# A change to a kernel

A Trainium2 kernel in Tile. Each change is traced through the code before it is run; then its result is given, and at the end why.

## The inputs

From the reference program:

~~~python
D_MODEL = 1024
BATCH = 1
SEQ = 256
DEPTH = 1
GRID_W = 64
CTX_LEN = 256
RET_HEADS = 8
RET_QK_DIM = 128
RET_V_DIM = 256
RET_QK = RET_HEADS * RET_QK_DIM
RET_V = RET_HEADS * RET_V_DIM
RET_CHUNK = 128
ROPE_BASE = 10000.0
CONV_DIM = D_MODEL
CONV_WIDTH = 31
N_BRANCHES = 2
N_GROUPS = 4
EXPERTS_PER_GROUP = 8
N_EXPERTS = N_GROUPS * EXPERTS_PER_GROUP
EXPERT_TOP_K = 2
EXPERT_FF = 512
LN_EPS = 1e-5
ALPHA = (2.0 * DEPTH) ** 0.25
BETA = (8.0 * DEPTH) ** -0.25
Q_OFF = 0
K_OFF = Q_OFF + RET_QK
V_OFF = K_OFF + RET_QK
G_OFF = V_OFF + RET_V
GLU_OFF = G_OFF + RET_V
GATE_OFF = GLU_OFF + 2 * CONV_DIM
IN_COLS = GATE_OFF + N_BRANCHES * D_MODEL
kernel_name = 'hybrid_retention_conformer_hmoe_block'
~~~

The reference program's inputs, by name, type and shape:

~~~text
x: float32 [1, 256, 1024]
c: float32 [1, 1024]
ctx: float32 [1, 256, 1024]
c_ctx: float32 [1024]
w_ada: float32 [1, 1024, 6144]
b_ada: float32 [1, 6144]
w_in: float32 [1, 1024, 10240]
b_in: float32 [1, 10240]
ret_decay_fwd: float32 [1, 8]
ret_decay_bwd: float32 [1, 8]
w_ret_out: float32 [1, 2048, 1024]
conv_dw: float32 [1, 31, 1024]
conv_dw_b: float32 [1, 1024]
conv_ln_g: float32 [1, 1024]
conv_ln_b: float32 [1, 1024]
w_conv_out: float32 [1, 1024, 1024]
b_conv_out: float32 [1, 1024]
w_mix_out: float32 [1, 1024, 1024]
b_mix_out: float32 [1, 1024]
ln1_g: float32 [1, 1024]
ln1_b: float32 [1, 1024]
w_router_grp: float32 [1, 1024, 4]
b_router_grp: float32 [1, 4]
w_router_exp: float32 [1, 1024, 32]
b_router_exp: float32 [1, 32]
w_exp_gate: float32 [1, 32, 1024, 512]
w_exp_up: float32 [1, 32, 1024, 512]
w_exp_down: float32 [1, 32, 512, 1024]
ln2_g: float32 [1, 1024]
ln2_b: float32 [1, 1024]
~~~

## The kernel

This version passes the check below. Parts that the changes do not touch are left out, as marked.

~~~python
import numpy as np
from contextlib import ExitStack
import concourse.bass as bass
import concourse.tile as tile
from concourse import mybir
from concourse._compat import with_exitstack
F32 = mybir.dt.float32
BF16 = mybir.dt.bfloat16
F32R = mybir.dt.float32r
I32 = mybir.dt.int32
AF = mybir.ActivationFunctionType
ALU = mybir.AluOpType
AX = mybir.AxisListType
PSUM = bass.MemoryType.PSUM
D = 1024
NT = 256
P = 128
# ... lines 18 to 20 left out
NE = 32
CAP = 64
# ... lines 23 to 38 left out
BUFS = {"W8": 4, "Q8": 3, "X8": 4, "Y8": 6, "U8": 4, "T1": 5, "b2": 2}
@with_exitstack
def tile_block(ctx, tc, a, out):
    nc = tc.nc
    V, S, G, T = nc.vector, nc.scalar, nc.gpsimd, nc.tensor
    sb = ctx.enter_context(tc.tile_pool(name="sb", bufs=1))
    dr = ctx.enter_context(tc.tile_pool(name="dr", bufs=1, space=bass.MemoryType.DRAM))
    psx = ExitStack()
    pp = psx.enter_context(tc.tile_pool(name="pp", bufs=1, space=PSUM))
# ... lines 48 to 50 left out
    def big(tag, shape, name, dt=F32):
        return sb.tile(shape, dt, tag=tag, name=name, bufs=BUFS[tag])
    def row1(name, shape=(P, NT)):
        return sb.tile(list(shape), F32, tag="T1", name=name, bufs=BUFS["T1"])
    def small(shape, name, dt=F32):
        return sb.tile([P] + list(shape), dt, name=name)
    def acc(name, shape=(P, 512)):
        return pp.tile(list(shape), F32, tag="acc", name=name, bufs=5)
    def misc(name, shape=(P, 512)):
        return pp.tile(list(shape), F32, tag="misc", name=name, bufs=3)
# ... lines 61 to 66 left out
    def bc(ap, shape):
        return ap.to_broadcast([P] + list(shape))
# ... lines 69 to 77 left out
        T.matmul(ps, st[0], mv[0], start=start, stop=False)
        T.matmul(ps, st[0], mv[1], start=False, stop=False)
        T.matmul(ps, st[1], mv[0], start=False, stop=stop)
    def keep_clock(n):
        ps = misc(f"clk{len(clk)}")
        clk.append(ps)
        for _ in range(n):
            T.matmul(ps[:, 0:P], ident, onef, start=True, stop=True)
    clk = []
    def proj_t(ps, wq, act, nk=8):
# ... lines 88 to 90 left out
    def rstd_ops(dst, var, ve, t, scale=1.0):
        ops = [lambda: V.tensor_scalar(ve, var, scale, EPS, op0=ALU.mult, op1=ALU.add),
               lambda: V.tensor_scalar(dst.bitcast(I32), ve.bitcast(I32), -0.5, float(0x5F3759DF),
                                       op0=ALU.mult, op1=ALU.add)]
        for _ in range(3):
            ops += [lambda: V.scalar_tensor_tensor(t, dst, -0.5, dst, op0=ALU.mult, op1=ALU.mult),
                    lambda: V.tensor_mul(t, t, ve),
                    lambda: V.scalar_tensor_tensor(dst, t, 1.5, dst, op0=ALU.add, op1=ALU.mult)]
        return ops
    def rstd(dst, var, n, name, fill):
        ve = sb.tile([P, n], F32, tag=f"rv{n}", name=name + "v", bufs=2)
        t = sb.tile([P, n], F32, tag=f"rt{n}", name=name + "t", bufs=2)
# ... lines 103 to 105 left out
    def load_root(name):
        root = sb.tile([P, 1], F32, tag="root", name=name, bufs=1)
        V.memset(root, 1.0)
        S.activation(root, root, AF.Sqrt)
    def rstd_pair(dst, var, name):
        ve, h, t = [sb.tile([P, 2], F32, tag=f"rp{i}", name=f"{name}_{i}", bufs=1) for i in range(3)]
        V.tensor_scalar(ve, var, EPS, None, op0=ALU.add)
        S.activation(dst, ve, AF.Sqrt)
        V.tensor_scalar(h, ve, -0.5, None, op0=ALU.mult)
# ... lines 115 to 117 left out
        V.scalar_tensor_tensor(dst, t, 1.5, dst, op0=ALU.add, op1=ALU.mult)
# ... lines 119 to 121 left out
    class Slice:
        def __init__(self, src, name):
            self.src, self.name, self.q = src, name, None
        def emit(self):
# ... lines 126 to 128 left out
            _, n1, n2 = src.shape
            q = big("Q8", [P, 2, n1, n2], self.name, F32R)
            S.activation(q[:, 0], src, AF.Copy)
            V.tensor_sub(q[:, 1], src, q[:, 0].bitcast(F32))
            self.q = (q[:, 0], q[:, 1])
    def lazy(fn, *args):
        box = []
        def get():
            if not box:
                box.append(fn(*args))
            return box[0]
        return get
    def step(mm, post=None, w=None, taps=0, wall=False):
        steps.append((mm, post, w, taps, wall))
    def pop_conv(n):
        for _ in range(min(n, len(conv_ops))):
            conv_ops.pop(0)()
# ... lines 146 to 151 left out
    def run_steps():
        for i, (mm, post, w, n, wall) in enumerate(steps):
# ... lines 154 to 168 left out
            if w is not None and side_ops:
                side_ops.pop(0)()
        steps.clear()
    ident = sb.tile([P, P], F32, name="ident")
    G.iota(ident, pattern=[[1, P]], base=0, channel_multiplier=-1, allow_small_or_imprecise_dtypes=True)
    tri = sb.tile([P, P], BF16, name="tri")
    V.tensor_scalar(tri, ident, 0.0, None, op0=ALU.is_gt)
    V.tensor_scalar(ident, ident, 0.0, None, op0=ALU.is_equal)
    V.scalar_tensor_tensor(tri, ident, float(BIG), tri, op0=ALU.mult, op1=ALU.add)
# ... lines 178 to 180 left out
    V.tensor_scalar(oner, ident, 0.0, 1.0, op0=ALU.mult, op1=ALU.add)
    onef = oner.bitcast(F32)
    zero = sb.tile([1, P], F32R, name="zero")
    V.tensor_scalar(zero, onef[0:1], 0.0, None, op0=ALU.mult)
    slot = sb.tile([P, CAP], F32, name="slot")
    G.iota(slot, pattern=[[1, CAP]], base=BIG, channel_multiplier=0, allow_small_or_imprecise_dtypes=True)
    before = sb.tile([P, 8, 8], F32, name="before")
    G.iota(before, pattern=[[-1, 8], [1, 8]], base=0, channel_multiplier=0, allow_small_or_imprecise_dtypes=True)
    V.tensor_scalar(before, before, 0.0, None, op0=ALU.is_gt)
    enum = sb.tile([P, NE], F32, name="enum")
    G.iota(enum, pattern=[[1, NE]], base=0, channel_multiplier=0, allow_small_or_imprecise_dtypes=True)
    zp = sb.tile([P, 8, NT + 2 * PAD], F32, tag="zp", name="zp", bufs=1)
# ... lines 193 to 198 left out
    for i, nm in enumerate(("ret_decay_fwd", "ret_decay_bwd")):
        gload(lgx[:, 8 * i:8 * i + 8], bass.AP(tensor=a[nm].tensor, offset=a[nm].offset, ap=[[0, P], [1, 8]]))
    def decay_rates():
        V.scalar_tensor_tensor(l1, lgx, -1.0, lgx, op0=ALU.mult, op1=ALU.max)
        S.activation(l1, l1, AF.Exp, scale=-1.0)
        V.tensor_scalar(l2, l1, 1.0, None, op0=ALU.add)
# ... lines 205 to 210 left out
        V.scalar_tensor_tensor(lg, lgx, 0.0, l1, op0=ALU.min, op1=ALU.subtract)
    pcol = sb.tile([P, 64], F32, name="pcol")
    mod = sb.tile([P, 2, 16], F32, name="mod")
    s32 = row1("s32", (P, 8, 32))
    V.memset(s32, 0.0)
    def load_cond():
        rows = row1("crow2", (16, P))
# ... lines 218 to 220 left out
        ps = misc("pps")
        T.transpose(ps[:, 0:16], rows, ident[:16, :16])
# ... lines 223 to 225 left out
    def load_params():
        rows = row1("prow", (48, P))
        load(rows[0:16], a["b_ada"][0, 0:2048].rearrange("(r c) -> r c", c=P))
        for i, nm in enumerate(("conv_dw_b", "conv_ln_g", "conv_ln_b", "b_conv_out")):
            load(rows[16 + 8 * i:24 + 8 * i], a[nm][0].rearrange("(r c) -> r c", c=P))
        return rows
    def transpose_in(src, dst, name):
        for k2 in range(4):
            ps = misc(f"{name}{k2}", (P, 2, NT))
            for kk in range(2):
                for t in range(2):
                    T.transpose(ps[:, kk, t * P:(t + 1) * P],
                                src[:, t, (2 * k2 + kk) * P:(2 * k2 + kk + 1) * P], ident)
            S.activation(dst[:, 2 * k2:2 * k2 + 2, :], ps, AF.Copy)
    def modulate(src, dst, r, k0, k1, name):
        for k in range(k0, k1):
            sh, sc = mod[:, r, k:k + 1], mod[:, r, 8 + k:9 + k]
            u = row1(f"{name}{k}")
            S.activation(dst[0][:, k, :], src[:, k, :], AF.Identity, scale=sc, bias=sh)
            if r:
                S.activation(u, src[:, k, :], AF.Identity, scale=sc, bias=sh)
            else:
                V.tensor_scalar(u, src[:, k, :], sc, sh, op0=ALU.mult, op1=ALU.add)
# ... lines 249 to 254 left out
    taps = sb.tile([P, 8, TAPS], F32, tag="wr", name="taps", bufs=1)
    xT = big("X8", [P, 8, NT], "xT")
    brow = row1("brow", (80, P))
# ... lines 258 to 266 left out
        ps, w = adas[cb], adas["w", cb, r]
# ... lines 268 to 270 left out
    def ada_row(cb):
        row = adas["r", cb] = sb.tile([P, 512], F32, tag="b2", name=f"adr{cb}", bufs=2)
        S.activation(row, adas[cb], AF.Copy)
    def ada_mod(cb):
        row = adas["r", cb]
        pt = misc(f"adt{cb}", (P, 4, P))
        for c in range(4):
            T.transpose(pt[:, c, :], row[:, c * P:(c + 1) * P], ident)
        m = mod[:, :, 4 * cb:4 * cb + 4]
        V.tensor_reduce(m.rearrange("p r c -> p c r"), pt.rearrange("p c (j r) -> p c r j", r=32)[:, :, 0:2, :],
# ... lines 281 to 287 left out
    def params():
        ps = misc("pps2")
        T.transpose(ps[:, 0:48], start["p"], ident[:48, :48])
# ... lines 291 to 295 left out
    def more_params(_):
        ps = misc("pbs")
        T.transpose(ps[:, 0:80], brow, ident[:80, :80])
        V.tensor_copy(bcol, ps[:, 0:80])
        ps = misc("pts", (P, 8, 32))
        for k in range(8):
            T.transpose(ps[:, k, 0:TAPS], crow[:, k * P:(k + 1) * P], ident[:TAPS, :TAPS])
# ... lines 303 to 320 left out
    slab = sb.tile([P, 8, NT], F32, tag="S8", name="slab", bufs=1)
    csum = slab[:, 6]
    def conv_pair(c0):
        ac = {}
        def first(ct):
            ac[ct] = slab[:, 4 + ct % 2]
            V.tensor_scalar(ac[ct], zp[:, ct, 1:1 + NT], taps[:, ct, 1:2], pcol[:, 32 + ct:33 + ct],
                            op0=ALU.mult, op1=ALU.add)
        def tap_(j, ct):
            dst = ac[ct] if j else zp[:, ct, 0:NT]
            V.scalar_tensor_tensor(dst, zp[:, ct, j:j + NT], taps[:, ct, j:j + 1], ac[ct],
                                   op0=ALU.mult, op1=ALU.add)
        pair = (c0, c0 + 1)
        conv_ops.extend(lambda ct=ct: first(ct) for ct in pair)
        for j in list(range(2, TAPS)) + [0]:
            conv_ops.extend(lambda j=j, ct=ct: tap_(j, ct) for ct in pair)
        conv_ops.append(lambda: G.tensor_add(csum, csum if c0 else zc[:, 0], zc[:, 1 if c0 == 0 else c0]))
        if c0:
            conv_ops.append(lambda: G.tensor_add(csum, csum, zc[:, c0 + 1]))
# ... lines 340 to 347 left out
    def glu(hb):
        ws = gws[hb] = [lazy(load_glu, hb, r) for r in range(2)]
        box = {}
        def mm(kq, q, between=None):
# ... lines 352 to 355 left out
            for i in range(2):
                for h in range(2):
                    if between and (i, h) in between:
                        between[(i, h)]()
                    cs = slice(256 * h + P * i, 256 * h + P * i + P)
                    for kk in range(2):
                        k = 2 * kq + kk
                        mm3(box[i][:, h], (q[0][:, kk, cs], q[1][:, kk, cs]), (ulat[0][:, k, :], ulat[1][:, k, :]),
                            False, k == 7 and h == 1)
        def post():
            for i in range(2):
                ct, ps = 2 * hb + i, box[i]
                sg = row1(f"sgz{ct}")
                S.activation(sg, ps[:, 1, :], AF.Sigmoid, bias=bcol[:, 56 + ct:57 + ct])
                V.scalar_tensor_tensor(zp[:, ct, PAD:PAD + NT], ps[:, 0, :], bcol[:, 48 + ct:49 + ct], sg,
                                       op0=ALU.add, op1=ALU.mult)
# ... lines 372 to 376 left out
        sl = gsl[hb] = [Slice(lambda kq=kq: ws[kq // 2]()[:, 2 * (kq % 2):2 * (kq % 2) + 2, :], f"qz{hb}_{kq}")
# ... lines 378 to 388 left out
    def take(g, n):
        for _ in range(n):
            next(g, None)
# ... lines 392 to 437 left out
    rope = sb.tile([P, 2, NT], F32, tag="rope", name="rope", bufs=1)
# ... lines 439 to 447 left out
    def rope_out(dst, ps, bcl, name):
        t = row1(name)
        S.activation(dst, ps, AF.Identity, bias=bcol[:, bcl:bcl + 1])
# ... lines 451 to 485 left out
    def proj_n(c0, acts, emit, name, ntap):
        ws = [lazy(load_rows, w_in, 512 * r, c0, f"{name}w{r}") for r in range(2)]
        box = {}
        def mm(kq, wq):
            if kq == 0:
                i = 2 * (len(nbias) % 2)
                nbias.append(name)
# ... lines 493 to 503 left out
        for kq in range(4):
            step(lambda q, kq=kq: mm(kq, q), post if kq == 3 else None,
                 Slice(lambda kq=kq: ws[kq // 2]()[:, 2 * (kq % 2):2 * (kq % 2) + 2, :], f"{name}q{kq}"), ntap)
# ... lines 507 to 520 left out
    def decay_a(p):
        for h in (2 * p, 2 * p + 1):
            dp = dps[h] = big("Y8", [P, 2, 4, NT], f"dp{h}")
            S.activation(dp[:, 0, 0:2], dist[:, 0], AF.Exp, scale=lg[:, h:h + 1])
            S.activation(dp[:, 1, 0:2], dist[:, 1], AF.Exp, scale=lg[:, 8 + h:9 + h])
    def decay_b(p):
        for h in (2 * p, 2 * p + 1):
            dp = dps[h]
            S.activation(dp[:, 0, 2:4], dist[:, 2], AF.Exp, scale=lg[:, h:h + 1])
            S.activation(dp[:, 1, 2:4], dist[:, 3], AF.Exp, scale=lg[:, 8 + h:9 + h])
        for h in (2 * p, 2 * p + 1):
# ... lines 532 to 534 left out
            for t in range(2):
                G.tensor_add(dp[:, 0, t, t * P:(t + 1) * P], dp[:, 0, t, t * P:(t + 1) * P], ident)
    def decay(pos_, p):
        return call(pos_, step, lambda _: decay_a(p)) + call(pos_ + 1, step, lambda _: decay_b(p))
    def scores(h):
# ... lines 540 to 547 left out
        def post():
            dp = dps[h]
            for s in range(2):
                V.scalar_tensor_tensor(dp[:, 1, 2 * s:2 * s + 2], box[s], KSCALE, dp[:, 0, 2 * s:2 * s + 2],
                                       op0=ALU.mult, op1=ALU.mult)
        step(mm, post)
    def retain(p):
# ... lines 555 to 564 left out
        def post():
            st = sb.tile([P, 4, 6], F32, tag="st", name=f"st{p}", bufs=2)
            mv = sb.tile([P, 4, 2], F32, tag="mv", name=f"mv{p}", bufs=2)
            rs = sb.tile([P, 4], F32, tag="rs", name=f"rs{p}", bufs=2)
# ... lines 569 to 573 left out
            def fill(i):
                if more:
                    more.pop(0)()
# ... lines 577 to 582 left out
            rstd(rs, mv[:, :, 1], 4, f"hn{p}", fill)
            while more:
                fill(0)
            box["n"] = mv, rs
        def post2():
            sr, (mv, rs) = srs[p], box["n"]
            for i in range(4):
                hh, t = divmod(i, 2)
                o = sr[:, 1, t, hh * NT:(hh + 1) * NT]
                V.tensor_scalar(o, box[hh][:, t], mv[:, i, 0:1], rs[:, i:i + 1], op0=ALU.subtract, op1=ALU.mult)
# ... lines 593 to 600 left out
    last = []
    def ret_t(p, c2):
        box = {}
        def mm(_):
# ... lines 605 to 607 left out
            for cc in range(2):
                for t in range(2):
                    T.transpose(ps[:, cc, t * P:(t + 1) * P],
                                srs[p][:, 1, t, (2 * c2 + cc) * P:(2 * c2 + cc + 1) * P], ident)
        def post():
            rT, ps = rTs[p], box["ps"]
            S.activation(rT[:, 0, 2 * c2:2 * c2 + 2], ps, AF.Copy)
            V.tensor_sub(rT[:, 1, 2 * c2:2 * c2 + 2], ps, rT[:, 0, 2 * c2:2 * c2 + 2].bitcast(F32))
        step(mm, post)
    def ret_out(p):
        ws = [lazy(load_rows, a["w_ret_out"][0], 512 * p, 512 * ch, f"wro{p}_{ch}") for ch in range(2)]
        for i in range(4):
# ... lines 620 to 629 left out
                    V.tensor_copy(yaT[:, 2 * i:2 * i + 2], box["ps"])
                else:
                    V.tensor_add(yaT[:, 2 * i:2 * i + 2], yaT[:, 2 * i:2 * i + 2], box["ps"])
            step(mm, post, Slice(lambda ch=ch, c2=c2: ws[ch]()[:, :, 256 * c2:256 * c2 + 256], f"qro{p}_{i}"), NTAP[5])
# ... lines 634 to 636 left out
    V.tensor_reduce(sel, ident.rearrange("p (a b) -> p b a", b=32)[:, 0:1], op=ALU.add, axis=AX.X)
    V.tensor_add(sel, sel, ident[:, 33:34])
    def ada_rest(cb):
        box = {}
        def b2(name, n=P):
            return sb.tile([n, 512], F32, tag="b2", name=f"{name}{cb}", bufs=2)
        def load_r(r):
            box[r] = load_rows(w_ada, 512 * r, 512 * cb, f"wa{cb}_{r}", "X8")
        def products():
# ... lines 646 to 651 left out
            row = box["row"] = b2("adr")
            S.activation(row, ps, AF.Copy)
            gload(row[33:34], a["b_ada"][:, 512 * cb:512 * cb + 512])
        def total():
            ps = misc(f"adb{cb}")
            T.matmul(ps[0:1], sel, box["row"], start=True, stop=True)
            box["sum"] = b2("ads", 1)
            S.activation(box["sum"], ps[0:1], AF.Copy)
# ... lines 660 to 662 left out
    def side_plan():
        rest = [ada_rest(cb) for cb in range(4, 12)]
        ops = [None] * SIDE0 + [None] * (8 * SIDE)
        for i, r in enumerate(rest):
            for j, fn in enumerate(r):
                if fn is not None:
                    n = SIDE0 + SIDE * i + j
                    while len(ops) <= n:
                        ops.append(None)
# ... lines 672 to 677 left out
    def conv_mean(_):
        while conv_ops:
            conv_ops.pop(0)()
        mu = misc("cmu")[:, 0:NT]
        T.matmul(mu, onef, csum, start=True, stop=True)
        V.scalar_tensor_tensor(zc, mu[:, None, :].to_broadcast([P, 8, NT]), -1.0 / D, zc,
                               op0=ALU.mult, op1=ALU.add)
# ... lines 685 to 692 left out
    def conv_rstd():
        crs, ve, t = row1("crs"), row1("crsv"), row1("crst")
        nbox["rs"] = crs
        def newton():
            for _ in range(3):
                G.tensor_mul(t, crs, crs)
                G.tensor_mul(t, t, ve)
                G.tensor_scalar(t, t, -0.5, 1.5, op0=ALU.mult, op1=ALU.add)
# ... lines 701 to 705 left out
    def conv_act(ct):
        def go(_):
# ... lines 708 to 710 left out
            z = row1(f"zs{ct}")
            S.activation(z, zc[:, ct], AF.Silu, scale=pcol[:, 40 + ct:41 + ct], bias=pcol[:, 48 + ct:49 + ct])
            S.activation(zT[0][:, ct], z, AF.Copy)
# ... lines 714 to 717 left out
    def gate(i, ct):
# ... lines 719 to 721 left out
        cs = slice((ct % 2) * P, (ct % 2) * P + P)
# ... lines 723 to 733 left out
        step(mm, post, Slice(lambda: gw_[i, hb]()[:, :, cs], f"qg{i}_{ct}"))
    def conv_out(ct):
# ... lines 736 to 738 left out
        cs = slice((ct % 2) * P, (ct % 2) * P + P)
# ... lines 740 to 743 left out
        def post():
# ... lines 745 to 747 left out
            V.scalar_tensor_tensor(y, box["ps"][:, 0:NT], pcol[:, 56 + ct:57 + ct], y, op0=ALU.add, op1=ALU.mult)
# ... lines 749 to 751 left out
        step(mm, post, Slice(lambda: gw_["c", hb]()[:, :, cs], f"qco{ct}"))
    def y_split(ct):
        y = sg_[ct // 4][:, 1, ct % 4]
        S.activation(ybox["y"][0][:, ct], y, AF.Copy)
# ... lines 756 to 765 left out
    def rows_load(_):
        arow_bcast(tmp[:, 1], 4)
        bcast(tmp[:, 0], a["b_mix_out"][0], D)
        arow_bcast(gtf, 10)
    def rows_load2(_):
        for q in range(2):
            ln1[q] = row1(f"ln1_{q}")
            G.memset(ln1[q], 0.0)
            for i, nm in enumerate(("ln1_g", "ln1_b")):
                gload(ln1[q][64 * i:64 * i + 33:32], a[nm].rearrange("o (c q f) -> q (o c) f", c=2, q=2)[q])
# ... lines 776 to 780 left out
    def rows_use(_):
        for t in range(2):
            V.scalar_tensor_tensor(xr[:, t], xr[:, t], ALPHA, tmp[:, 0], op0=ALU.mult, op1=ALU.add)
        G.tensor_scalar(cf[:, 0], cf[:, 0], 1.0, 1.0, op0=ALU.mult, op1=ALU.add)
# ... lines 785 to 789 left out
    gtf = sb.tile([P, D], F32, name="gtf")
# ... lines 791 to 793 left out
    def weave(main, *sides):
        at = {}
        for side in sides:
            for pos_, fn in side:
                at.setdefault(pos_, []).append(fn)
        n = 0
        for g in main:
            for _ in g:
                n += 1
                for fn in at.pop(n, []):
                    if callable(fn):
                        fn()
                    else:
                        next(fn, None)
        for pos_ in sorted(at):
            for fn in at[pos_]:
                if callable(fn):
                    fn()
                else:
                    next(fn, None)
# ... lines 814 to 823 left out
    slots = first + ["S8", "X8"] + ["Y8"] * 4 + ["U8"] + body[1:] + ["Y8"]
    while len(slots) < NCYC:
        slots += ["S8", "X8"] + ["Y8"] * 4 + body[1:] + ["Y8"]
    while len(slots) < 6 * NE - 24:
        slots += cyc
    while len(slots) < 6 * NE:
# ... lines 830 to 832 left out
    for e0 in range(0, NE, 2):
        for e in (e0, e0 + 1):
            for nm in ("gate", "up"):
                plan += [(e, nm, r) for r in range(2)]
        if e0 == 0:
            plan = [(0, "gate", 1), (0, "up", 1), (1, "gate", 1), (1, "up", 1),
                    (0, "gate", 0), (0, "up", 0), (1, "gate", 0), (1, "up", 0)]
        plan += [(e, "down", cb) for cb in range(2) for e in (e0, e0 + 1)]
# ... lines 841 to 845 left out
    def load_to(n):
        while len(wts) < min(n, len(plan)):
            i = len(wts)
            e, nm, r = plan[i]
            t = sb.tile([P, 4, 512], F32, tag=slots[i], name=f"w{nm}{e}_{r}", bufs=BUFS.get(slots[i], 1))
            if nm != "down":
                load(t, a[f"w_exp_{nm}"][0, e, 512 * r:512 * r + 512].rearrange("(p k) f -> p k f", p=P))
            elif e < NE - 2:
                t = t.rearrange("p (j c) f -> p j (c f)", j=2)
                load(t, a["w_exp_down"][0, e, 256 * r:256 * r + 256].rearrange("(p j) d -> p j d", j=2))
            else:
                ends.append((t, a["w_exp_down"][0, e].rearrange("(h p j) d -> h p j d", h=2, j=2), 512 * r))
# ... lines 858 to 862 left out
            wts[e, nm, r] = t
# ... lines 864 to 876 left out
    weave([one(gate, 0, 0), one(gate, 0, 1), one(gate, 1, 0), one(gate, 1, 1),
           one(gate, 0, 2), one(gate, 0, 3), one(gate, 1, 2), one(gate, 1, 3), ret_out(3)],
          call(1, scores, 6), call(2, scores, 7), call(4, lambda: last.append(retain(3))), call(QPOS, step, lambda _: last[0]()),
# ... lines 880 to 887 left out
    for hb in (2, 3):
        for i in range(2):
            for ct in (2 * hb, 2 * hb + 1):
                gate(i, ct)
# ... lines 892 to 901 left out
    def mix_q(cb, kq, box):
# ... lines 903 to 915 left out
        def post():
            if kq == 3:
                cs = slice(512 * cb, 512 * cb + 512)
                r_ = [sb.tile([P, 512], F32, tag="b2", name=f"r{cb}_{t}", bufs=2) for t in range(2)]
                for t in range(2):
                    V.tensor_mul(r_[t], box["ps"][t], tmp[:, 1, cs])
                    V.tensor_add(xr[:, t, cs], xr[:, t, cs], r_[t])
                    V.bn_stats(st1[:, t, cb], xr[:, t, cs])
# ... lines 924 to 927 left out
    wr = sb.tile([P, 8, 36], F32, tag="wr", name="wr", bufs=1)
    rb = small((36,), "rb")
    def router_load(_):
        wrg = row1("wrg", (P, 2, 16))
        gload(wrg, a["w_router_grp"][0].rearrange("(r p k) e -> p r (k e)", p=P, r=2))
        wre = row1("wre", (P, 2, 128))
# ... lines 934 to 936 left out
        for o, n, nm in ((0, 4, "b_router_grp"), (4, 32, "b_router_exp")):
            gload(rb[:, o:o + n], bass.AP(tensor=a[nm].tensor, offset=a[nm].offset, ap=[[0, P], [1, n]]))
# ... lines 939 to 945 left out
        ps = misc("rbias")[:, 0:72].rearrange("p (i e) -> p i e", i=2)
        T.matmul(ps, onef, wsum, start=True, stop=True)
# ... lines 948 to 952 left out
    def router_t(r, t):
# ... lines 954 to 956 left out
        ps = misc(f"ut{r}{t}", (P, 4, P))
        for k in range(4):
            T.transpose(ps[:, k], xrk[:, t, r, k], ident)
        S.activation(rtr["x"][:, 4 * r:4 * r + 4, t * P:(t + 1) * P], ps, AF.Copy)
# ... lines 961 to 966 left out
            router_t(0, t)
    L = small((2, 36), "L")
    for cb in range(2):
        box = {}
        for kq in range(4):
            mix_q(cb, kq, box)
            if cb == 0 and kq == 0:
                step(lambda _: y_split(7))
                step(rows_use)
            if cb == 0 and kq == 1:
                step(router_load)
            if cb == 1 and kq == 0:
                step(lambda _: load_to(NL[7]))
            if cb == 1 and kq == 1:
                step(router_fold)
                step(router_half)
            if cb == 1 and kq == 2:
                step(router_fold2)
                step(lambda _: load_root("root1"))
    side_plan()
    run_steps()
    assert not side_ops and not conv_ops
    load_to(NL[8])
    lns = [sb.tile([P, 512], F32R, tag="b2", name=f"lns{q}", bufs=2) for q in range(2)]
    for q in range(2):
        cs = slice(256 * q, 256 * q + 256)
        S.activation(lns[0][:, cs], ln1[q], AF.Copy)
        G.tensor_sub(lns[1][:, cs], ln1[q], lns[0][:, cs].bitcast(F32))
    xns = [big("U8", [P, 2, D], f"xn{s}", F32R).rearrange("p t (r k q) -> p t r k q", r=2, k=4) for s in "hl"]
    def xn_low(E, t, r):
        E.tensor_sub(xns[1][:, t, r], xrk[:, t, r], xns[0][:, t, r].bitcast(F32))
    mv1 = small((2, 2), "mv1")
    rs1, nb1, ng1 = small((2,), "rs1"), small((2,), "nb1"), small((2,), "ng1")
    router_t(1, 0)
    router_mm(0, 0)
    router_mm(0, 1)
    keep_clock(KC0)
    router_t(1, 1)
    router_mm(1, 0)
    keep_clock(KC1)
    router_mm(1, 1)
    keep_clock(KC2)
    for t in range(2):
        V.bn_aggr(mv1[:, t], st1[:, t])
    V.tensor_scalar(ng1, mv1[:, :, 0], -1.0, None, op0=ALU.mult)
    rstd_pair(rs1, mv1[:, :, 1], "l1")
    V.tensor_mul(nb1, ng1, rs1)
    for t in range(2):
        V.scalar_tensor_tensor(L[:, t], wsum[:, 1], ng1[:, t:t + 1], rtr["pl"][t][:, 0:36],
                               op0=ALU.mult, op1=ALU.add)
        V.scalar_tensor_tensor(L[:, t], L[:, t], rs1[:, t:t + 1], rb, op0=ALU.mult, op1=ALU.add)
    S.activation(xr[:, 0], xr[:, 0], AF.Identity, scale=rs1[:, 0:1], bias=nb1[:, 0:1])
    G.tensor_scalar(xr[:, 1], xr[:, 1], rs1[:, 1:2], nb1[:, 1:2], op0=ALU.mult, op1=ALU.add)
    for t in range(2):
        S.activation(xns[0][:, t], xrk[:, t], AF.Copy)
    xn_low(G, 0, slice(0, 2))
    lgr = L[:, :, 0:4]
    ler = L[:, :, 4:36].rearrange("p t (g j) -> p t g j", g=4)
    def rank(val, n, name):
        cmp, rk = row1(name + "c", (P, 2, 2, n, n)), small((2, n), name)
        gt, eq = cmp[:, 0], cmp[:, 1]
        vi, vj = bc(val[:, :, :, None], (2, n, n)), bc(val[:, :, None, :], (2, n, n))
        V.tensor_tensor(eq, vi, vj, op=ALU.is_equal)
        V.tensor_tensor(gt, vi, vj, op=ALU.is_gt)
        V.tensor_mul(eq, eq, bc(before[:, None, 0:n, 0:n], (2, n, n)))
        V.tensor_add(gt, gt, eq)
        V.tensor_reduce(rk, gt.rearrange("p t i j -> p t j i"), op=ALU.add, axis=AX.X)
        return rk
    og, m8 = small((2, 4), "og"), small((2, 8), "m8")
    ig4, ig = row1("ig4", (P, 2, 4, 8)), small((2, 8), "ig")
    M, W = sb.tile([P, 2, 32], BF16, name="M"), small((2, 32), "W")
    def spread(dst, v8):
        V.tensor_mul(dst.rearrange("p t (g j) -> p t g j", g=4), bc(v8[:, :, None, :], (2, 4, 8)),
                     bc(og[:, :, :, None], (2, 4, 8)))
    V.tensor_scalar(og, rank(lgr, 4, "rkg"), 1.0, None, op0=ALU.is_lt)
    V.tensor_mul(ig4, ler, bc(og[:, :, :, None], (2, 4, 8)))
    V.tensor_reduce(ig, ig4.rearrange("p t g j -> p t j g"), op=ALU.add, axis=AX.X)
    V.tensor_scalar(m8, rank(ig, 8, "rke"), 2.0, None, op0=ALU.is_lt)
    spread(M, m8)
    xn_low(V, 1, 1)
# ... lines 1047 to 1053 stand in the diff
            clk.append(pclk)
            for _ in range(n):
                T.matmul(pclk[:, 0:P], ident, onef, start=True, stop=True)
# ... lines 1057 to 1063 stand in the diff
    keep_clock2(KC4)
    ppos = bank("gu", "ppos", (P, 2, 32))
    T.matmul(ppos[:, 0], tri, M[:, 0], start=True, stop=True)
    T.matmul(ppos[:, 1], oneh, M[:, 0], start=True, stop=False)
    T.matmul(ppos[:, 1], tri, M[:, 1], start=False, stop=True)
    keep_clock2(KC3)
    pos = small((2, 32), "pos")
    def weights():
        gm, em = small((2, 1), "gm"), small((2, 1), "em")
        gs, es, sw = small((2, 1), "gs"), small((2, 1), "es"), small((2, 1), "sw")
        ge = small((2, 4), "ge")
        V.tensor_reduce(gm, lgr, op=ALU.max, axis=AX.X)
        V.tensor_sub(ge, lgr, bc(gm, (2, 4)))
        S.activation(ge, ge, AF.Exp)
        V.tensor_reduce(em, ig, op=ALU.max, axis=AX.X)
        V.tensor_sub(ig, ig, bc(em, (2, 8)))
        S.activation(ig, ig, AF.Exp)
        V.tensor_reduce(gs, ge, op=ALU.add, axis=AX.X)
        V.reciprocal(gs, gs)
        V.tensor_reduce(es, ig, op=ALU.add, axis=AX.X)
        V.reciprocal(es, es)
        V.tensor_mul(ig, ig, bc(es, (2, 8)))
        V.tensor_mul(ig, ig, m8)
        V.tensor_reduce(sw, ig, op=ALU.add, axis=AX.X)
        V.reciprocal(sw, sw)
        V.tensor_mul(sw, sw, gs)
        V.tensor_mul(ig, ig, bc(sw, (2, 8)))
        spread(W, ig)
    cnt = small((1,), "cnt")
    cnt_i = small((1,), "cnt_i", I32)
    xe = {}
    ohq = sb.tile([P, 4, 2, 4, CAP], F32R, tag="zp", name="ohq", bufs=1)
    dhs = [ohq[:, 2 + cb].rearrange("p t e s -> p (t e s)") for cb in range(2)]
    ohrs = {}
    st2 = small((2, 4, 6), "st2")
    def gather(c):
        ohr = ohrs[c] = ohq[:, c % 2] if c else sb.tile([P, 2, 4, CAP], F32R, tag="rope", name="ohr", bufs=1)
        for t in range(2):
            V.tensor_tensor(ohr[:, t], bc((pos if c else ppos)[:, t, 4 * c:4 * c + 4, None], (4, CAP)),
                            bc(slot[:, None, :], (4, CAP)), op=ALU.is_equal)
        xe[c] = big("X8" if c == 1 else "U8", [P, 8, 4 * CAP], f"xe{c}")
        if c == 0:
            V.tensor_copy(pos, ppos)
        yield
        for k2 in (2, 3, 0, 1):
            ps = bank("mi", f"ga{c}_{k2}", (P, 2, 4 * CAP))
            for kk in range(2):
                k = 2 * k2 + kk
                for i, (t, s) in enumerate(((0, 0), (0, 1), (1, 0), (1, 1))):
                    T.matmul(ps[:, kk], xns[s][:, t, k // 4, k % 4], ohr[:, t], start=(i == 0), stop=(i == 3))
            for kk in range(2):
                k = 2 * k2 + kk
                if kk and c:
                    V.tensor_scalar(xe[c][:, k], ps[:, kk], fsc[:, k:k + 1], fsh[:, k:k + 1],
                                    op0=ALU.mult, op1=ALU.add)
                else:
                    S.activation(xe[c][:, k], ps[:, kk], AF.Identity, scale=fsc[:, k:k + 1], bias=fsh[:, k:k + 1])
            yield
    def gate_up(ps, e, j, k, start, stop):
        c, i = divmod(e, 4)
        w = wts[e, ("gate", "up")[j], k // 4]
        for hf in range(2):
            T.matmul(ps[64 * hf:64 * hf + 64, j], xe[c][:, k, CAP * i:CAP * i + CAP],
                     w[:, k % 4, NT * hf:NT * hf + NT], start=start, stop=stop)
    def swiglu(e, ps):
        h = row1(f"h{e}")
        S.activation(h, ps[:, 0], AF.Silu)
        V.tensor_mul(h, h, ps[:, 1])
        return h
    def hidden(e):
        ps = bank("gu", f"gu{e}", (P, 2, NT))
        for j in range(2):
            for k in range(8):
                gate_up(ps, e, j, k, k == 0, k == 7)
        return swiglu(e, ps)
    def first_hidden():
        ps = [bank("gu", f"gu{e}", (P, 2, NT)) for e in range(2)]
        for e in range(2):
            T.matmul(ps[e], zero, xns[0][0:1, 0, 0], start=True, stop=False)
        for r in (1, 0):
            for e in range(2):
                for j in range(2):
                    for k in range(4 * r, 4 * r + 4):
                        gate_up(ps[e], e, j, k, False, j == 1 and k == 3)
# ... lines 1148 to 1191 stand in the diff
            for ch in range(4):
                for x in range(2):
                    if last:
                        w = wts[e0 + x, "down", cb][:, ch, cs]
                    else:
                        w = wts[e0 + x, "down", ch // 2][:, ch % 2, 512 * cb:512 * cb + 512]
                    T.matmul(ps[64 * x:64 * x + 64], hT[x][:, ch % 2, 64 * (ch // 2):64 * (ch // 2) + 64],
# ... lines 1199 to 1240 stand in the diff
        def down_half(q):
            product(ps[q], 1, half[q])
            down_scale(q)
# ... lines 1244 to 1252 stand in the diff
                stats(t, q)
        down_scale(1)
# ... lines 1255 to 1261 stand in the diff
                V.tensor_add(yacc[:, t, cs], yacc[:, t, cs], py[t])
            for t in range(2):
                stats(t, 2 + q)
    def overflow():
        room = row1("room", (P, 5, NE))
        wov, we, eq = room[:, 0:2], room[:, 2:4], room[:, 4]
        V.tensor_scalar(wov, pos, float(BIG + CAP - 1), None, op0=ALU.is_gt)
        V.tensor_mul(wov, wov, W)
        e_f = small((1,), "e_f")
        V.memset(e_f, 0.0)
        wc = small((2, 1), "wc")
        hid = big("U8", [P, 2, 4, NT], "ohid")
        ow = big("Y8", [P, 4, 512], "ow")
        hn = hid[:, 0].rearrange("p (t j) n -> p t (j n)", t=2)
        hTo = hid[:, 1]
        xoT = big("Y8", [P, 8, NT], "xoT")
        for k in range(8):
            for s in range(2):
                pt = bank("mi", f"oxt{k}_{s}", (P, 2, P))
                for t in range(2):
                    T.transpose(pt[:, t], xns[s][:, t, k // 4, k % 4].bitcast(F32), ident)
                if s == 0:
                    V.tensor_copy(xoT[:, k], pt)
                else:
                    V.tensor_add(xoT[:, k], xoT[:, k], pt)
            V.tensor_scalar(xoT[:, k], xoT[:, k], fsc[:, k:k + 1], fsh[:, k:k + 1], op0=ALU.mult, op1=ALU.add)
        with tc.For_i(0, NE, 1) as e:
            V.tensor_scalar(eq, enum, e_f, None, op0=ALU.is_equal)
            V.tensor_mul(we, wov, bc(eq[:, None, :], (2, NE)))
# ... lines 1291 to 1297 stand in the diff
                for r in range(2):
                    load(ow, w[:, r])
                    for t in range(2):
                        for k in range(4):
                            T.matmul(pg[nm, t], xoT[:, 4 * r + k, t * P:(t + 1) * P], ow[:, k],
                                     start=(r == 0 and k == 0), stop=(r == 1 and k == 3))
            for t in range(2):
                S.activation(hn[:, t], pg["gate", t], AF.Silu)
                V.tensor_mul(hn[:, t], hn[:, t], pg["up", t])
            for j in range(2):
                pt = bank("mi", f"oht{j}", (P, 2, NT))
                for jj in range(2):
                    for t in range(2):
                        cc = 2 * j + jj
                        T.transpose(pt[:, jj, t * P:(t + 1) * P], hn[:, t, cc * P:(cc + 1) * P], ident)
                V.tensor_copy(hTo[:, 2 * j:2 * j + 2], pt)
            wd = a["w_exp_down"][0][bass.ds(e, 1)].rearrange("o (c p) d -> p (o c) d", p=P)
            for cb in range(2):
# ... lines 1316 to 1327 stand in the diff
    xn_low(V, 1, 0)
    yacc = xr
    for cb in range(2):
        cs = slice(512 * cb, 512 * cb + 512)
        for i, op in enumerate((ALU.mult, ALU.add)):
            for t in range(2):
                if i:
                    V.scalar_tensor_tensor(yacc[:, t, cs], lnb[1, cb], ALPHA, yacc[:, t, cs], op0=ALU.mult, op1=op)
                else:
                    V.scalar_tensor_tensor(yacc[:, t, cs], xr[:, t, cs], ALPHA, lnb[0, cb], op0=ALU.mult, op1=op)
    next(g0)
    next(g0)
    def rest():
        for _ in g0:
# ... lines 1342 to 1348 stand in the diff
        V.tensor_copy(cnt_i, cnt)
    ln2 = None
    for e0 in range(0, NE, 2):
        load_to(6 * e0 + len(first))
        side = iter(())
        if e0 % 4 == 2 and e0 + 2 < NE:
            side = gather(e0 // 4 + 1)
        expert_pair(e0, side)
        for _ in side:
            pass
        load_to(6 * e0 + 12 + len(cyc))
        if e0 == NE - 4:
            with tc.If(nc.values_load(cnt_i[0:1, 0:1], min_val=0, max_val=NT) > CAP):
                overflow()
        if e0 == LN2[0]:
            ln2 = big("Y8", [P, 2, D], "ln2")
            gload(ln2[0:1, 0], a["ln2_g"])
            gload(ln2[0:1, 1], a["ln2_b"])
        if e0 == LN2[1]:
            for i in range(4):
                ps = bank("mi", f"l2r{i}")
                cs = slice(512 * (i % 2), 512 * (i % 2) + 512)
                T.matmul(ps, onef[0:1], ln2[0:1, i // 2, cs], start=True, stop=True)
                S.activation(ln2[:, i // 2, cs], ps, AF.Copy)
    mv2 = small((2, 2), "mv2")
    rs2, nb2 = small((2,), "rs2"), small((2,), "nb2")
    for t in range(2):
        V.bn_aggr(mv2[:, t], st2[:, t])
    rstd_pair(rs2, mv2[:, :, 1], "l2")
    V.scalar_tensor_tensor(nb2, mv2[:, :, 0], -1.0, rs2, op0=ALU.mult, op1=ALU.mult)
    for cb in (1, 0):
        cs = slice(512 * cb, 512 * cb + 512)
        S.activation(yacc[:, 1, cs], yacc[:, 1, cs], AF.Identity, scale=rs2[:, 1:2], bias=nb2[:, 1:2])
    for E, t, cb in ((V, 0, 0), (V, 0, 1), (G, 1, 1), (V, 1, 0)):
        cs = slice(512 * cb, 512 * cb + 512)
        o = yacc[:, t, cs]
        if t:
            E.tensor_mul(o, o, ln2[:, 0, cs])
            E.tensor_add(o, o, ln2[:, 1, cs])
        else:
            E.scalar_tensor_tensor(o, o, mv2[:, 0, 0:1], ln2[:, 0, cs], op0=ALU.subtract, op1=ALU.mult)
            E.scalar_tensor_tensor(o, o, rs2[:, 0:1], ln2[:, 1, cs], op0=ALU.mult, op1=ALU.add)
        nc.sync.dma_start(out[0, P * t:P * t + P, cs], o)
def constants():
    n_freq = 32
    inv = (10000.0 ** (-np.arange(n_freq) / n_freq)).astype(np.float32)
    t = np.arange(NT)
    ang = np.concatenate([(t // 64).astype(np.float32)[:, None] * inv,
                          (t % 64).astype(np.float32)[:, None] * inv], axis=-1)
    cos, sin = np.cos(ang.astype(np.float64)).T, np.sin(ang.astype(np.float64)).T
    tab = np.stack([np.concatenate([cos, cos]), np.concatenate([-sin, sin])], axis=1)
    return {"rope_tab": np.ascontiguousarray(tab.astype(np.float32))}
_INS = ["x", "c", "ctx", "c_ctx", "w_ada", "b_ada", "w_in", "b_in", "ret_decay_fwd", "ret_decay_bwd",
        "w_ret_out", "conv_dw", "conv_dw_b", "conv_ln_g", "conv_ln_b", "w_conv_out", "b_conv_out",
        "w_mix_out", "b_mix_out", "ln1_g", "ln1_b", "w_router_grp", "b_router_grp", "w_router_exp",
        "b_router_exp", "w_exp_gate", "w_exp_up", "w_exp_down", "ln2_g", "ln2_b"]
_OUTS = [((1, NT, D), "float32")]
def kernel(**inputs):
    import concourse.bacc as bacc
    from concourse.bass_utils import run_bass_kernel_spmd
    nc = bacc.Bacc("TRN2", target_bir_lowering=False, num_devices=1)
    feed = {name: np.ascontiguousarray(inputs[name]) for name in _INS}
    feed.update(constants())
    arrays, args = {}, {}
    for name, arr in feed.items():
        arrays[f"in_{name}_dram"] = arr
        args[name] = nc.dram_tensor(f"in_{name}_dram", arr.shape, mybir.dt.from_np(arr.dtype),
                                    kind="ExternalInput").ap()
    shape, dtype = _OUTS[0]
    out = nc.dram_tensor("out_0_dram", shape, mybir.dt.from_np(np.dtype(dtype)), kind="ExternalOutput").ap()
    with tile.TileContext(nc) as tc:
        tile_block(tc, args, out)
    r = run_bass_kernel_spmd(nc, [arrays], core_ids=[0])
    return r.results[0]["out_0_dram"]
~~~

## The check

Each version is built for the chip and then run in the instruction-level simulator with its race detector on. The run must end, and the outputs must be finite and agree with the reference within bounds. A version can fail by a data race, a semaphore race, a deadlock, NaN or inf, wrong values, a read of memory that it has not written, or a refusal by the build. The simulator fills memory that was never written with NaN and refuses most reads of bytes that still belong to an earlier tile. Tile gives a tile its slot at its first write; tiles of one tag take their slots in the order in which the code first writes them, while other ready work may be reordered; a deadlock over slots is found when the kernel is built. The race detector takes semaphore waits and drains, with what follows from them, as order. Queue order serves between TensorE's matmuls and transposes, except in the row-tile case below; on another engine it does not order a compute instruction's write after an earlier compute instruction's read, whatever the distance. It also counts as data races, when nothing orders them, two engines on one PSUM bank and 32-partition quadrant, reads included; two matmuls from different row tiles of one tiling mode into one bank and quadrant; and two Pool instructions in which different Q7 cores both read or both write the same 16 partitions, the cores being counted from each operand's start partition. A wait on an engine's compute instruction covers its earlier compute instructions. Most reads of SBUF or PSUM bytes last written under another tensor's name are refused, padding included.

## Change 1, to the kernel above

~~~diff
--- before.py
+++ after.py
@@ -1047,7 +1047,7 @@
     psx.close()
     qx = ctx.enter_context(tc.tile_pool(name="qx", bufs=2, space=PSUM))
     def bank(tag, name, shape=(P, 512)):
-        return qx.tile(list(shape), F32, tag=tag, name=name, bufs=2)
+        return qx.tile(list(shape), F32, tag=tag, name=name, bufs=4 if tag == "y" else 2)
     def keep_clock2(n, tag="mi"):
         if n:
             pclk = bank(tag, f"clkq{len(clk)}")
@@ -1057,7 +1057,7 @@
     lnb = {}
     for cb in range(2):
         for i in range(2):
-            lnb[i, cb] = bank(("dn", "y")[i], f"lnb{i}{cb}")
+            lnb[i, cb] = bank("y", f"lnb{i}{cb}")
             p0 = 64 * i + 32 * cb
             for q in range(2):
                 T.matmul(lnb[i, cb], oner[p0:p0 + 1], lns[q][p0:p0 + 1], start=(q == 0), stop=(q == 1))
@@ -1148,44 +1148,61 @@
             if r:
                 rest()
         return [swiglu(e, ps[e]) for e in range(2)]
-    def hidden_t(e, h):
-        pt = bank("mi", f"ht{e}", (P, 2, P))
-        hj = h.rearrange("p (q j) -> p j q", j=2)
-        for j in range(2):
-            T.transpose(pt[:, j], hj[:, j], ident)
-        hT = row1(f"hT{e}", (P, 2, P))
-        V.tensor_copy(hT, pt)
-        return hT
-    behind = []
+    places = {}
+    ysum = {}
+    def scatter(e0, cb):
+        sT, d = places[e0]
+        for t in range(2):
+            if (t, cb) not in ysum:
+                ysum[t, cb] = bank("y", f"y{cb}_{t}")
+            for i in range(2):
+                T.matmul(ysum[t, cb], sT[:, t * P:(t + 1) * P], d[cb][i],
+                         start=(e0 == 0 and i == 0), stop=(e0 == NE - 4 and i == 1))
+    def flush():
+        for cb in range(2):
+            cs = slice(512 * cb, 512 * cb + 512)
+            for t in range(2):
+                r_ = sb.tile([P, 512], F32, tag="b2", name=f"yr{cb}_{t}", bufs=2)
+                V.tensor_mul(r_, ysum[t, cb], gtf[:, cs])
+                V.tensor_add(yacc[:, t, cs], yacc[:, t, cs], r_)
     def expert_pair(e0, side):
         c, i = divmod(e0, 4)
+        last = e0 + 2 == NE
         next(side, None)
         if e0 == 0:
             hs = first_hidden()
         else:
             hs = [hidden(e0)]
-            while behind:
-                behind.pop(0)()
+            if last:
+                for cb in range(2):
+                    scatter(e0 - 2, cb)
+                flush()
             next(side, None)
             hs.append(hidden(e0 + 1))
             next(side, None)
-        hT = [hidden_t(e0, hs[0])]
+        pt = bank("mi", f"ht{e0}", (P, 2, 2, P))
+        hT = []
+        for x in range(2):
+            if 0 < e0 and not last:
+                scatter(e0 - 2, x)
+            hj = hs[x].rearrange("p (q j) -> p j q", j=2)
+            for j in range(2):
+                T.transpose(pt[:, x, j], hj[:, j], ident)
+            hT.append(row1(f"hT{e0 + x}", (P, 2, P)))
+            V.tensor_copy(hT[x], pt[:, x])
         pt = bank("mi", f"st{e0}")
+        oh = [ohq[:, c % 2, t, i:i + 2].rearrange("p e s -> p (e s)").bitcast(F32) for t in range(2)]
         for t in range(2):
-            T.transpose(pt[:, t * P:(t + 1) * P],
-                        ohq[:, c % 2, t, i:i + 2].rearrange("p e s -> p (e s)").bitcast(F32), ident)
+            T.transpose(pt[:, t * P:(t + 1) * P], oh[t], ident)
         for t in range(2):
-            T.matmul(pt[:, NT:NT + 2], ohq[:, c % 2, t, i:i + 2].rearrange("p e s -> p (e s)").bitcast(F32),
-                     W[:, t, e0:e0 + 2], start=(t == 0), stop=(t == 1))
+            T.matmul(pt[:, NT:NT + 2], oh[t], W[:, t, e0:e0 + 2], start=(t == 0), stop=(t == 1))
         sT = sb.tile([P, NT], F32R, tag="T1", name=f"sT{e0}", bufs=BUFS["T1"])
         ws = sb.tile([P, 1], F32, tag="ws", name=f"ws{e0}", bufs=1)
-        V.tensor_copy(sT, pt[:, 0:NT])
         for x in range(2):
             V.tensor_copy(ws[64 * x:64 * x + 64], pt[64 * x:64 * x + 64, NT + x:NT + x + 1])
-        last = e0 + 2 == NE
+        V.tensor_copy(sT, pt[:, 0:NT])
         if last:
             keep_clock2(KT[0], "gu")
-        hT.append(hidden_t(e0 + 1, hs[1]))
         next(side, None)
         ds_ = {}
         def product(ps, cb, cs):
@@ -1199,42 +1216,21 @@
                              w, start=(ch == 0), stop=(ch == 3))
                     if last and (cb, ch, x) == (0, 0, 0):
                         keep_clock2(KT[1], "gu")
-        def down(cb):
-            ps = bank("dn", f"dn{e0}_{cb}")
-            product(ps, cb, slice(0, 512))
-            ds_[cb] = sb.tile([P, 512], F32, tag="b2", name=f"ds{e0}_{cb}", bufs=2)
-            weigh(ds_[cb], ps, slice(512 * cb, 512 * cb + 512))
-            if not last:
-                d, dh = ds_[cb], dhs[cb]
-                dl = sb.tile([P, 512], F32R, tag="b2", name=f"dl{e0}_{cb}", bufs=2)
-                S.activation(dh, d, AF.Copy)
-                V.tensor_sub(dl, d, dh.bitcast(F32))
-                ds_[cb] = dh, dl
         def weigh(dst, ps, cs):
             V.scalar_tensor_tensor(dst, ps, ws, gtf[:, cs], op0=ALU.mult, op1=ALU.mult)
-        def scatter(cb):
-            cs = slice(512 * cb, 512 * cb + 512)
-            for t in range(2):
-                py = bank("y", f"y{e0}_{cb}_{t}")
-                st_ = sT[:, t * P:(t + 1) * P]
-                if last:
-                    T.matmul(py, st_.bitcast(F32), ds_[cb], start=True, stop=True)
-                else:
-                    for i in range(2):
-                        T.matmul(py, st_, ds_[cb][i], start=(i == 0), stop=(i == 1))
-                V.tensor_add(yacc[:, t, cs], yacc[:, t, cs], py)
         if not last:
-            down(0)
-            down(1)
+            places[e0] = sT, [None, None]
+            for cb in range(2):
+                ps = bank("mi", f"dn{e0}_{cb}")
+                product(ps, cb, slice(0, 512))
+                dh, dl = dhs[cb], sb.tile([P, 512], F32R, tag="b2", name=f"dl{e0}_{cb}", bufs=2)
+                S.activation(dh, ps, AF.Copy, scale=ws)
+                V.scalar_tensor_tensor(dl, ps, ws, dh.bitcast(F32), op0=ALU.mult, op1=ALU.subtract)
+                places[e0][1][cb] = dh, dl
             next(side, None)
-            scatter(0)
-            behind.append(lambda: scatter(1))
-            next(side, None)
-            if e0 == NE - 4:
-                behind.pop()()
             return
         half = [slice(256 * q, 256 * q + 256) for q in range(2)]
-        ps = [bank("dn", f"dn{e0}_1_{q}")[:, 0:256] for q in range(2)]
+        ps = [bank("gu", f"dn{e0}_1_{q}")[:, 0:256] for q in range(2)]
         ds_[1] = sb.tile([P, 512], F32, tag="b2", name=f"ds{e0}_1", bufs=2)
         def stats(t, q):
             V.bn_stats(st2[:, t, q], yacc[:, t, 256 * q:256 * q + 256])
@@ -1244,9 +1240,15 @@
         def down_scale(q):
             weigh(ds_[1][:, half[q]], ps[q], slice(512 + 256 * q, 768 + 256 * q))
         load_root("root2")
-        down(0)
+        p0 = bank("mi", f"dn{e0}_0")
+        product(p0, 0, slice(0, 512))
+        ds_[0] = sb.tile([P, 512], F32, tag="b2", name=f"ds{e0}_0", bufs=2)
+        weigh(ds_[0], p0, slice(0, 512))
         down_half(0)
-        scatter(0)
+        for t in range(2):
+            py = bank("y", f"y{e0}_0_{t}")
+            T.matmul(py, sT[:, t * P:(t + 1) * P].bitcast(F32), ds_[0], start=True, stop=True)
+            V.tensor_add(yacc[:, t, 0:512], yacc[:, t, 0:512], py)
         product(ps[1], 1, half[1])
         for q in range(2):
             for t in range(2):
@@ -1255,7 +1257,7 @@
         py = {}
         for q in range(2):
             for t in range(2):
-                py[t] = bank(("y", "gu")[q], f"y{e0}_1_{t}_{q}")[:, 0:256]
+                py[t] = bank("y", f"y{e0}_1_{t}_{q}")[:, 0:256]
                 T.matmul(py[t], sT[:, t * P:(t + 1) * P].bitcast(F32), ds_[1][:, half[q]], start=True, stop=True)
             cs = slice(512 + 256 * q, 768 + 256 * q)
             for t in range(2):
@@ -1291,7 +1293,7 @@
             V.tensor_reduce(wc, we, op=ALU.add, axis=AX.X)
             V.tensor_scalar(e_f, e_f, 1.0, None, op0=ALU.add)
             pg = {}
-            for nm, tag in (("gate", "gu"), ("up", "dn")):
+            for nm, tag in (("gate", "gu"), ("up", "mi")):
                 w = a[f"w_exp_{nm}"][0][bass.ds(e, 1)].rearrange("o (r p k) f -> p r (o k) f", p=P, r=2)
                 for t in range(2):
                     pg[nm, t] = bank(tag, f"o{nm}{t}")
@@ -1316,12 +1318,11 @@
                 cs = slice(512 * cb, 512 * cb + 512)
                 load(ow, wd[:, :, cs])
                 for t in range(2):
-                    py = bank("y", f"oy{cb}_{t}")
+                    py = bank("gu", f"oy{cb}_{t}")
                     for cc in range(4):
                         T.matmul(py, hTo[:, cc, t * P:(t + 1) * P], ow[:, cc], start=(cc == 0), stop=(cc == 3))
-                    r_ = sb.tile([P, 512], F32, tag="b2", name=f"oyr{cb}_{t}", bufs=2)
-                    V.tensor_mul(r_, py, gtf[:, cs])
-                    V.scalar_tensor_tensor(yacc[:, t, cs], r_, wc[:, t], yacc[:, t, cs],
+                    V.tensor_mul(hn[:, t], py, gtf[:, cs])
+                    V.scalar_tensor_tensor(yacc[:, t, cs], hn[:, t], wc[:, t], yacc[:, t, cs],
                                            op0=ALU.mult, op1=ALU.add)
     g0 = gather(0)
     next(g0)
@@ -1342,7 +1343,7 @@
             pass
         weights()
         V.tensor_copy(ohq[:, 0], ohrs[0].bitcast(F32))
-        pcnt = bank("dn", "pcnt")
+        pcnt = bank("mi", "pcnt")
         for t in range(2):
             T.matmul(pcnt[:, 0:NE], oneh, M[:, t], start=(t == 0), stop=(t == 1))
         V.tensor_reduce(cnt, pcnt[:, 0:NE], op=ALU.max, axis=AX.X)
~~~

### Trace

1. Inventory, in the diff's order.
- `bank`: tag "y" gets 4 slots, other tags 2.
- `lnb`: all four tiles are now in "y".
- `hidden_t` and `behind` go. `places`, `ysum`, `scatter(e0, cb)` and `flush()` arrive, using "y" banks and "b2".
- `expert_pair`: one "mi" bank `ht` of [P,2,2,P] serves both transposes. Scatter of the previous pair comes before each. `oh` is a local list, and `ws` is copied before `sT`.
- `down` goes. Products land in "mi", with `dh` by ScalarE using `scale=ws` and `dl` by VectorE. `gtf` moves to `flush`.
- Last pair: `dn30_1_q` in "gu", `dn30_0` in "mi", all `py` in "y".
- `overflow`: "up" in "mi", `oy` in "gu", scratch `hn[:, t]` instead of "b2".
- `pcnt` in "mi".

2. PSUM total. Each bank tile is at most 512 fp32 = 2 KiB. "y" 4 + "gu" 2 + "mi" 2 = 8 banks, exactly the eight. Does any `bank("dn", ...)` survive? The uses were lnb, down, the half list, the up tag and pcnt, and all five are changed. `ppos` is "gu"; `ga`, `l2r`, `oxt` and `oht` are "mi". The space fits.

3. `lnb`. First writes run (0,0), (1,0), (0,1), (1,1), each in its own "y" slot. The one-row operands start at partitions 0, 64, 32, 96, so they are different row tiles, and a shared bank would matter. Four tiles in four slots never share one. Both q matmuls of one tile use the same p0. The readers are the eight `V.scalar_tensor_tensor` into yacc, written before pair 0.

4. The `ysum` accumulation. Pair 0 issues no scatter. Pair 2 runs `scatter(0, 0)` and `scatter(0, 1)`: ysum[0,0], [1,0], [0,1], [1,1] are first written with `start=(e0 == 0 and i == 0)`. Their slots come free when the lnb readers finish, earlier on VectorE than anything written in pair 2. Middle trip e0=14: scatter(12, x), no start, no stop. Pair 28 scatters 26. Pair 30 scatters 28 with stop at i=1. Fifteen pairs (0 to 28) each enter once, and pair 30 goes through `py`.

5. Could another group clear those written bits? A `first_mm` clears its whole 2 KiB bank on the written quadrants, as the Trainium skill's PSUM page says. Each ysum tile is one full bank and holds its slot until `flush`. Everything between goes to "gu" or "mi", overflow included. The bits survive, and the first write covers all 128 partitions × 512 columns, so flush reads no unwritten bytes.

6. Slots of "b2" (2). Pair 0 writes dl0_0 and dl0_1, both held until pair 2's scatters. dl2_0 is written after those two scatters in program order, so it waits on something already issued. Does anything else ask for b2 in between? At e0=28 dl28_0 and dl28_1 are live through `overflow`; the old `oyr` tile there would have had no slot, but the new code writes `V.tensor_mul(hn[:, t], py, gtf[:, cs])`. Pair 30: scatter(28) for both cb frees the dl tiles, then four `yr` tiles rotate, then ds30_0, then ds30_1 (named earlier than ds30_0, but a slot comes at first write, in down_half). No cycle.

7. Slots of "T1" (5). Pair 0: h0, h1, hT0, hT1, sT0. Pair 2: h2 and h3 are written while sT0 lives; hT0 and hT1 are released by pair 0's products. hT2 makes four live. scatter(0,1) is issued before the transposes of h3, so sT0 and h2 can go before hT3 and sT2 are needed; even uncounted, hT3 is the fifth. In overflow, sT28 and `room` make two. In pair 30 sT28 ends before hidden(31). This closes.

8. The single buffers. `dhs[cb]` is written in pair e0 and read by scatter in pair e0+2, before that pair's `S.activation(dh, ps, ...)`. Emission order is read then write, and Tile tracks it. `gather` writes only `ohq[:, c % 2]`, indices 0 and 1, while dhs are 2 and 3. `ws` has one slot; its last readers are the ScalarE scale and the STT of cb=1 in the same pair. The later scatter uses sT and d only.

9. "mi" (2) in a pair: ht, st, dn_0, dn_1, with ga banks from `side` between them. ht is held until `V.tensor_copy(hT[x], pt[:, x])` for x=1, issued before st. TensorE writes the x=1 half of the bank while VectorE may read the x=0 half: same bank and quadrants, a collision if unordered. They are one tile, and Tile's same-bank tracking within a tensor orders them. dn_0 is read by ScalarE then VectorE, also one tile. Each new occupant waits only on readers already written. No hang.

10. Operand legality. `S.activation(dh, ps, AF.Copy, scale=ws)`: PSUM input, SBUF [P,1] scale, F32R output in SBUF. The skill's ScalarE text allows a per-partition pointer scale. It mentions special operand handling for Copy without detail, so builder acceptance is a small residual risk. `V.scalar_tensor_tensor(dl, ps, ws, dh.bitcast(F32), mult, subtract)` has one PSUM tensor and one SBUF tensor: legal. sT, dh and dl are all F32R writes.

11. Values. Previously d = ps·ws·gtf was scattered. gtf is a broadcast row depending only on the column, so it commutes with the scatter's sum over slots. flush multiplies by gtf[:, cs] once. dh + dl = ps·ws, with both engines rounding one product. Pair 30 still weighs by gtf through `weigh` and adds directly, so gtf is applied neither twice nor never.

12. flush against stats: flush adds all four (t, cb) pieces before hidden(31). The `stats` calls read yacc after the later adds of py. overflow's update of yacc at e0=28 precedes flush, and additions commute.

13. Last pair banks. "gu": gu30, gu31, clk, clk, dnq0, dnq1. The clk tiles have no reader, and all these writes contract over 128 rows, the same row tile. "y": y30_0_0 and _1, then four quarter tiles, in slots freed by flush and by each add. p0 in "mi" follows st.

14. overflow loop: gate0/1 in gu, up0/1 in mi, all released by silu and mul before oht (mi) and oy (gu). hn as scratch is overwritten after the four pairs of transposes read it; shape [P,512] matches py. The next trip rewrites hn by silu, after its reader. `w` and `ow` are unchanged.

15. `pcnt` in mi follows g0's ga banks and is released by the tensor_reduce. hT is created per x and used by product unchanged. `last` is defined before its first use, and side's generator is drained after each pair.

16. Weighing. No fault found. The riskiest new access is the set of four ysum banks kept open from pair 2 to pair 30 across the `If`. It is closed by the four "y" slots, by `start=(e0 == 0 and i == 0)`, and by overflow moving off "y" and "b2". What remains is builder acceptance of Copy with a tensor scale. The forecast is a pass.

Verdict before the run: it passes the check (chance of passing: 86 in 100).

### Result

The version passed the check. It also gave the right result on a Trainium2 chip.

## Why change 1 passed

A near version deadlocked:

~~~text
DeadlockException: Deadlock detected!
Tile oyr0_0_7723 (needed by I-7563, BassTileConditionalBlock from kernel.py::1363) is waiting for a slot of tag 'b2' of pool 'sb' (bufs=2); all of that tag's slots are held by dl28_0_7516, dl28_1_7528.
If the tiles on a line above must be live at the same time, raise bufs= for their tag or give some of them another tag.
  line 1421, in kernel: with tile.TileContext(nc) as tc:
~~~

From that version to this one:

~~~diff
--- before.py
+++ after.py
@@ -1322,7 +1322,6 @@
                     for cc in range(4):
                         T.matmul(py, hTo[:, cc, t * P:(t + 1) * P], ow[:, cc], start=(cc == 0), stop=(cc == 3))
-                    r_ = sb.tile([P, 512], F32, tag="b2", name=f"oyr{cb}_{t}", bufs=2)
-                    V.tensor_mul(r_, py, gtf[:, cs])
-                    V.scalar_tensor_tensor(yacc[:, t, cs], r_, wc[:, t], yacc[:, t, cs],
+                    V.tensor_mul(hn[:, t], py, gtf[:, cs])
+                    V.scalar_tensor_tensor(yacc[:, t, cs], hn[:, t], wc[:, t], yacc[:, t, cs],
                                            op0=ALU.mult, op1=ALU.add)
     g0 = gather(0)
~~~

The easiest place to break was the conditional `overflow()`, which stands between pair 28 and pair 30. Pair 28 stores `places[e0][1][cb] = dh, dl`, and its scatter is written only in pair 30, as `scatter(e0 - 2, cb)`. Both "b2" slots are therefore still held while `overflow()` is scheduled. In the old kernel `if e0 == NE - 4: behind.pop()()` finished the scatters before the `If`, so its "b2" scratch had a slot.

The near version kept `r_ = sb.tile([P, 512], F32, tag="b2", name=f"oyr{cb}_{t}", bufs=2)`. Its message names exactly this: tile oyr0_0 waits for tag 'b2', held by dl28_0 and dl28_1. The deciding rule comes from the message: a tile needs a free slot of its tag, and these holders' last reader stands after the block that waits. The passing version writes `V.tensor_mul(hn[:, t], py, gtf[:, cs])` instead. `hn` is already allocated inside `hid`, its transposes have read it, and `hn[:, t]` is 512 columns wide like `py`.

`py = bank("gu", ...)` matters for the same reason: the four `ysum` tiles hold all four "y" slots there. Leaving `oy` in "y" would likely deadlock too (not run).

The trace in hindsight. The forecast was right. Step 6 decided it: at e0=28 both `dl` tiles live through `overflow`, and "the old `oyr` tile there would have had no slot", which is what the near version's message reports. Step 5 closed the PSUM side.

Step 8 is false in "`gather` writes only `ohq[:, c % 2]`": for c = 0 it writes `ohr` in tag "rope", and `V.tensor_copy(ohq[:, 0], ohrs[0].bitcast(F32))` fills index 0 later. Every gather also writes `xe[c]`. `dhs` at indices 2 and 3 stay untouched, so the conclusion stands.

The result settles step 10's doubt: the build accepts `AF.Copy` with `scale=ws`, and the chip run gave the right result. Step 13 rests partly on the left-out `KT` values.

To carry over. When a change delays a consumer past a conditional block, list the tiles it keeps live there and check each tag that the block allocates from for as many free slots as the block needs, in SBUF and in PSUM.
